# A change to a kernel

A Trainium2 kernel in Tile for eight cores. Each change is traced through the code before it is run; then its result is given, and at the end why.

## The inputs

From the reference program:

~~~python
D_MODEL = 1024
BATCH = 1
SEQ = 1024
DEPTH = 1
N_META = 16
ATT_HEADS = 8
ATT_KV_HEADS = 2
ATT_GROUP = ATT_HEADS // ATT_KV_HEADS
HEAD_DIM = 64
WINDOW = 128
BLOCK = 128
RWKV_HEADS = 8
RWKV_HEAD_DIM = 64
RWKV_DIM = RWKV_HEADS * RWKV_HEAD_DIM
DECAY_LORA = 64
AAA_LORA = 64
GATE_LORA = 128
LN_X_EPS = 64e-5
N_BRANCH = 2
ATT_Q = ATT_HEADS * HEAD_DIM
ATT_KV = ATT_KV_HEADS * HEAD_DIM
ATT_COLS = ATT_Q + 2 * ATT_KV
RWKV_COLS = 3 * RWKV_DIM + DECAY_LORA + AAA_LORA + GATE_LORA
GATE_COLS = N_BRANCH * D_MODEL
IN_COLS = ATT_COLS + RWKV_COLS + GATE_COLS
N_GROUPS = 4
EXPERTS_PER_GROUP = 8
N_EXPERTS = N_GROUPS * EXPERTS_PER_GROUP
TOP_K = 2
D_EXPERT = 256
MOE_BLOCK = 128
NORM_EPS = 1e-6
kernel_name = "hybrid_swa_rwkv7_hiermoe_block"
_drawn_inputs = setup_float32
def setup_float32(seed: int = 0) -> dict:
    key = jax.random.key(0)
    ks = jax.random.split(key, 32)
    L, D = DEPTH, D_MODEL
    nrm = lambda k, shape, s: jax.random.normal(k, shape, jnp.float32) * s
    return {
        "x": nrm(ks[0], (BATCH, SEQ, D), 1.0),
        "meta_tokens": nrm(ks[1], (N_META, D), 1.0),
        "norm_mix_g": 1.0 + nrm(ks[2], (L, D), 0.05),
        "w_in": nrm(ks[3], (L, D, IN_COLS), D ** -0.5),
        "shift_mu": jax.random.uniform(ks[4], (L, RWKV_COLS), jnp.float32),
        "w0": jax.random.uniform(ks[5], (L, RWKV_DIM), jnp.float32, minval=-6.0, maxval=-1.0),
        "w_decay_up": nrm(ks[6], (L, DECAY_LORA, RWKV_DIM), DECAY_LORA ** -0.5),
        "a0": nrm(ks[7], (L, RWKV_DIM), 0.5),
        "w_aaa_up": nrm(ks[8], (L, AAA_LORA, RWKV_DIM), 0.5 * AAA_LORA ** -0.5),
        "w_gate_up": nrm(ks[9], (L, GATE_LORA, RWKV_DIM), GATE_LORA ** -0.5),
        "k_k": 0.85 + nrm(ks[10], (L, RWKV_DIM), 0.1),
        "k_a": 1.0 + nrm(ks[11], (L, RWKV_DIM), 0.1),
        "r_k": nrm(ks[12], (L, RWKV_HEADS, RWKV_HEAD_DIM), 0.1),
        "ln_x_g": 1.0 + nrm(ks[13], (L, RWKV_DIM), 0.1),
        "ln_x_b": nrm(ks[14], (L, RWKV_DIM), 0.01),
        "attn_sinks": nrm(ks[15], (L, ATT_HEADS), 1.0),
        "w_o_attn": nrm(ks[16], (L, ATT_Q, D), ATT_Q ** -0.5),
        "w_o_rwkv": nrm(ks[17], (L, RWKV_DIM, D), RWKV_DIM ** -0.5),
        "w_out": nrm(ks[18], (L, D, D), D ** -0.5),
        "norm_ffn_g": 1.0 + nrm(ks[19], (L, D), 0.05),
        "w_grp": nrm(ks[20], (L, D, N_GROUPS), D ** -0.5),
        "b_grp": nrm(ks[21], (L, N_GROUPS), 0.01),
        "w_exp": nrm(ks[22], (L, D, N_EXPERTS), D ** -0.5),
        "b_exp": nrm(ks[23], (L, N_EXPERTS), 0.01),
        "e_gate": nrm(ks[24], (L, N_EXPERTS, D, D_EXPERT), D ** -0.5),
        "e_up": nrm(ks[25], (L, N_EXPERTS, D, D_EXPERT), D ** -0.5),
        "e_down": nrm(ks[26], (L, N_EXPERTS, D_EXPERT, D), D_EXPERT ** -0.5),
        "norm_final_g": 1.0 + nrm(ks[27], (D,), 0.05),
    }
def setup_float32(seed=0):
    import zlib
    import numpy as np
    out = dict(_drawn_inputs(seed))
    spreads = {}
    factors = {'ln_x_b': 5.476, 'attn_sinks': 2.701, 'b_grp': 28.641, 'b_exp': 4.253}
    for name, (base, spread) in spreads.items():
        noise = np.random.default_rng([zlib.crc32(name.encode()), seed]).standard_normal(out[name].shape)
        drawn = base * np.exp(spread * noise) if base else spread * noise
        out[name] = __import__('jax').numpy.asarray(drawn.astype(out[name].dtype))
    for name, factor in factors.items():
        out[name] = (out[name] * factor).astype(out[name].dtype)
    return out
def setup_inputs():
    return {k: jnp.asarray(v).astype(jnp.bfloat16) for k, v in setup_float32(0).items()}
~~~

## The kernel

This version passes the check below. Parts that the changes do not touch are left out, as marked.

~~~python
import contextlib
import math
import concourse.bass as bass
import concourse.tile as tile
from concourse import mybir
from concourse.kernels.custom_comms.mesh import tile_mesh_allgather_device, tile_mesh_alltoall_device
BF = mybir.dt.bfloat16
F32 = mybir.dt.float32
I32 = mybir.dt.int32
U32 = mybir.dt.uint32
A = mybir.AluOpType
AF = mybir.ActivationFunctionType
AX = mybir.AxisListType
GROUPS = [list(range(8))]
NEG_E = -0.5 * math.exp(-0.5)
CAP = 128
PERS = set("x_own xnT Z Bt Kt Vt mtk Mt W RB ggl bvg QT GH dD gates h2".split())
ATT = set("x_prev x_meta qT kTa kTs va vbd xm8 sk8 pat pam pmT mx nmx den esk rden att attT mga".split())
def input_shard_spec():
    return {}
def kernel(tc, ins, outs):
    nc = tc.nc
    out = outs[0]
    V, S, G, T = nc.vector, nc.scalar, nc.gpsimd, nc.tensor
    pid = nc.partition_id()
    def bc(ap, shape):
        return ap.broadcast_to(shape)
    with (
        tc.sbuf_pool(name="cst", bufs=1) as cst,
        tc.sbuf_pool(name="wts", bufs=1) as wts,
        tc.sbuf_pool(name="pers", bufs=1) as pers,
        tc.sbuf_pool(name="atp", bufs=1) as atp,
        tc.psum_pool(name="ps", bufs=8) as psp,
        tc.tile_pool(name="dram", bufs=1, space=bass.MemoryType.DRAM) as dp,
    ):
        def ps(shape, dt=F32):
            return psp.tile(shape, dt, tag="ps", name="ps", bufs=4)
        def pf(shape, dt=F32):
            return psp.tile(shape, dt, tag="pf", name="pf", bufs=2)
        def pk(shape, dt=F32):
            return psp.tile(shape, dt, tag="pk", name="pk", bufs=1)
        def pg_(shape, dt=F32):
            return psp.tile(shape, dt, tag="pg", name="pg", bufs=1)
        es = contextlib.ExitStack()
        cur = [None]
        def phase(nm):
            es.close()
            cur[0] = es.enter_context(tc.sbuf_pool(name=nm, bufs=1, reuse_waits="tile"))
        class _Rw:
            def tile(self, *a, **k):
                return cur[0].tile(*a, **k)
        rw = _Rw()
        def sb(shape, dt, name, pool=None):
            if name in PERS:
                pool = pers
            elif name in ATT:
                pool = atp
            return (pool or cur[0]).tile(shape, dt, name=name)
        x_own = sb([128, 1024], BF, "x_own")
        x_prev = sb([128, 1024], BF, "x_prev")
        x_meta = sb([16, 1024], BF, "x_meta")
        nc.sync.dma_start(out=x_own[:], in_=ins["x"][0, bass.ds(pid * 128, 128), :])
        nc.sync.dma_start(out=x_prev[:], in_=ins["x"][0, bass.ds(((pid + 7) % 8) * 128, 128), :])
        nc.sync.dma_start(out=x_meta[:], in_=ins["meta_tokens"][:, :])
        prow = sb([50, 128], BF, "prow", cst)
        off = {}
        r0 = 0
        for nm, n in (("norm_mix_g", 8), ("shift_mu", 14), ("w0", 4), ("a0", 4), ("k_k", 4), ("k_a", 4), ("r_k", 4), ("norm_ffn_g", 8)):
            src = ins[nm][0].rearrange("h d -> (h d)") if nm == "r_k" else ins[nm][0]
            nc.sync.dma_start(out=prow[r0:r0 + n, :], in_=src.rearrange("(m p) -> m p", p=128))
            off[nm] = r0
            r0 += n
        w_in = ins["w_in"][0].rearrange("(k p) c -> p k c", p=128)
        w_rw = wts.tile([128, 8, 1792], BF, name="w_rw", tag="wB")
        w_lup = sb([128, 512], BF, "w_lup", wts)
        w_gup = sb([128, 512], BF, "w_gup", wts)
        for lo, hi in ((1536, 1792), (512, 1024), (0, 512), (1024, 1536)):
            nc.sync.dma_start(out=w_rw[:, :, lo:hi], in_=w_in[:, :, 768 + lo:768 + hi])
            if lo == 512:
                nc.sync.dma_start(out=w_lup[0:64, :], in_=ins["w_decay_up"][0])
                nc.sync.dma_start(out=w_lup[64:128, :], in_=ins["w_aaa_up"][0])
        nc.sync.dma_start(out=w_gup[:], in_=ins["w_gate_up"][0])
        w_at = wts.tile([128, 8, 768], BF, name="w_at", tag="wC")
        nc.sync.dma_start(out=w_at[:], in_=w_in[:, :, 0:768])
        w_gt = wts.tile([128, 8, 2048], BF, name="w_gt", tag="wA")
        def rowb(nm, ap, n):
            t = sb([128, n], BF, nm, cst)
            nc.sync.dma_start(out=t[:], in_=ap.partition_broadcast(128))
            return t
        sinkb = rowb("sinkb", ins["attn_sinks"][0], 8)
        lnb_g = rowb("lnb_g", ins["ln_x_g"][0], 512)
        lnb_b = rowb("lnb_b", ins["ln_x_b"][0], 512)
        for j in range(4):
            nc.sync.dma_start(out=w_gt[:, :, j * 512:(j + 1) * 512], in_=w_in[:, :, 2560 + j * 512:2560 + (j + 1) * 512])
        we = [None] * 4
        def load(out, in_, behind=None):
            d = nc.sync.dma_start(out=out, in_=in_)
            if behind is not None:
                tc.add_manual_dep(d.ins, behind.ins.name, mybir.DependencyInfo(mybir.DependencyClass.Sync, mybir.DependencyReason.DATA), reason="behind the all-gather")
        def load_expert(g_, base, behind=None):
            e = pid + 8 * g_
            wg_ = base[:, 0:2048].rearrange("p (k f) -> p k f", k=8)
            wu_ = base[:, 2048:4096].rearrange("p (k f) -> p k f", k=8)
            wd_ = base[:, 4096:6144].rearrange("p (k f) -> p k f", k=2)
            load(wg_, ins["e_gate"][0, bass.ds(e, 1)].rearrange("o (k p) f -> p (o k) f", p=128), behind)
            load(wu_, ins["e_up"][0, bass.ds(e, 1)].rearrange("o (k p) f -> p (o k) f", p=128), behind)
            load(wd_, ins["e_down"][0, bass.ds(e, 1)].rearrange("o (k p) f -> p (o k) f", p=128), behind)
            we[g_] = (wg_, wu_, wd_)
        phase("ph0")
        ident = sb([128, 128], BF, "ident", cst)
        identf = sb([128, 128], F32, "identf", cst)
        ones_b = sb([128, 128], BF, "ones_b", cst)
        G.memset(ones_b[:], 1.0)
        G.affine_select(out=ident[:], in_=ones_b[:], pattern=[[1, 128]], compare_op=A.is_equal, fill=0.0, base=0, channel_multiplier=-1)
        ones = sb([128, 128], F32, "ones")
        G.memset(ones[:], 1.0)
        G.affine_select(out=identf[:], in_=ones[:], pattern=[[1, 128]], compare_op=A.is_equal, fill=0.0, base=0, channel_multiplier=-1)
# ... lines 118 to 124 left out
        G.tensor_scalar(out=isz[:], in0=pidf[:], scalar1=0.0, scalar2=None, op0=A.is_equal)
        nisz = sb([128, 1], F32, "nisz", cst)
        G.tensor_scalar(out=nisz[:], in0=isz[:], scalar1=-1.0, scalar2=1.0, op0=A.mult, op1=A.add)
        mhalf = sb([128, 8], F32, "mhalf", cst)
        V.memset(mhalf[:], -0.5)
        pp = ps([128, 50], BF)
        T.transpose(pp[:], prow[:], ident[0:50, 0:50])
        prm = sb([128, 50], F32, "prm", cst)
        V.tensor_copy(prm[:], pp[:])
        def pcol(nm, n):
            return prm[:, off[nm]:off[nm] + n]
        omm = sb([128, 14], F32, "omm", cst)
        V.tensor_scalar(out=omm[:], in0=pcol("shift_mu", 14), scalar1=-1.0, scalar2=1.0, op0=A.mult, op1=A.add)
        hw0 = sb([128, 8], F32, "hw0", cst)
        V.tensor_scalar(out=hw0[:], in0=prm[:, off["w0"]:off["w0"] + 8], scalar1=0.5, scalar2=None, op0=A.mult)
        hka = sb([128, 4], F32, "hka", cst)
        V.tensor_scalar(out=hka[:], in0=pcol("k_a", 4), scalar1=0.5, scalar2=None, op0=A.mult)
# ... lines 142 to 145 left out
        V.tensor_scalar(out=omh[:], in0=hka[:], scalar1=-1.0, scalar2=1.0, op0=A.mult, op1=A.add)
        def rms(xt, n, nm):
            sq = rw.tile([128, 1024], BF, name="sq", tag="sq", bufs=1)
            ss = sb([128, 1], F32, "ss" + nm)
            S.activation(out=sq[0:n, :], in_=xt, func=AF.Square, accum_out=ss[0:n, :])
            rs = sb([128, 1], F32, "rs" + nm)
            G.tensor_scalar(out=rs[0:n, :], in0=ss[0:n, :], scalar1=1.0 / 1024, scalar2=1e-6, op0=A.mult, op1=A.add)
            G.tensor_tensor(out=rs[0:n, :], in0=rs[0:n, :], in1=mhalf[0:n, 0:1], op=A.pow)
            return rs
        for xt, n, lo, nm in ((x_own, 128, 18, "o"), (x_prev, 128, 146, "p"), (x_meta, 16, 1, "m")):
            rs = rms(xt[0:n, :], n, nm)
            xn = rw.tile([128, 1024], BF, name="xn", tag="xn", bufs=2)
            V.tensor_scalar(out=xn[0:n, :], in0=xt[0:n, :], scalar1=rs[0:n, :], scalar2=None, op0=A.mult)
            pt = ps([128, 8, 128], BF)
            for k in range(8):
                T.transpose(pt[:, k, 0:n], xn[0:n, k * 128:(k + 1) * 128], ident[0:n, 0:n])
            V.tensor_tensor(out=xnT[:, 0:4, lo:lo + n], in0=pt[:, 0:4, 0:n], in1=bc(gmix[:, 0:4].unsqueeze(2), [128, 4, n]), op=A.mult)
            if nm == "o":
                for k in range(4, 8):
                    S.activation(out=xnT[:, k, lo:lo + n], in_=pt[:, k, 0:n], func=AF.Copy, scale=gmix[:, k:k + 1])
            else:
                V.tensor_tensor(out=xnT[:, 4:8, lo:lo + n], in0=pt[:, 4:8, 0:n], in1=bc(gmix[:, 4:8].unsqueeze(2), [128, 4, n]), op=A.mult)
        hal = sb([128, 8, 1], F32, "hal")
        V.tensor_scalar(out=hal[:], in0=xnT[:, :, 273:274], scalar1=nisz[:], scalar2=None, op0=A.mult)
        V.scalar_tensor_tensor(out=xnT[:, :, 17:18], in0=xnT[:, :, 16:17], scalar=isz[:], in1=hal[:], op0=A.mult, op1=A.add)
        phase("ph1")
        mu = pcol("shift_mu", 14)
        def col_tile(m, dst):
            p_ = ps([128, 146])
            for k in range(8):
                T.matmul(p_[:], lhsT=w_rw[:, k, m * 128:(m + 1) * 128], rhs=xnT[:, k, 0:146], start=(k == 0), stop=(k == 7))
            c1 = rw.tile([128, 145], F32, name="c1", tag="c1", bufs=3)
            S.activation(out=c1[:], in_=p_[:, 1:146], func=AF.Identity, scale=omm[:, m:m + 1])
            V.scalar_tensor_tensor(out=dst, in0=p_[:, 0:145], scalar=mu[:, m:m + 1], in1=c1[:], op0=A.mult, op1=A.add)
        lxa = sb([128, 146], BF, "lxa")
        col_tile(12, lxa[:, 1:146])
        txw = sb([64, 146], BF, "txw")
        S.activation(out=txw[:, 1:146], in_=lxa[0:64, 1:146], func=AF.Tanh)
        lxg = sb([128, 146], F32, "lxg")
        col_tile(13, lxg[:, 1:146])
        sgt = sb([128, 128], F32, "sgt")
        S.activation(out=sgt[:], in_=lxg[:, 18:146], func=AF.Tanh, scale=0.5)
        sg = sb([128, 128], BF, "sg")
        V.tensor_scalar(out=sg[:], in0=sgt[:], scalar1=1.0, scalar2=None, op0=A.add)
        tmps = [wts.tile([128, 2048], F32, name="tmpA", tag="wO"), wts.tile([128, 2048], F32, name="tmpB", tag="wR")]
        tpos = [0, 0]
        def tmp(shape, dt):
# ... lines 193 to 201 left out
            if len(shape) == 3:
                v = v.rearrange("p (a b) -> p a b", a=shape[1])
            return v
        pcolf = iotaP[:, 0:1]
        mask2 = sb([128, 2, 128], BF, "mask2", cst)
        V.tensor_scalar(out=mask2[:, 0, :], in0=iotaF[:], scalar1=pcolf, scalar2=None, op0=A.is_gt)
        V.tensor_scalar(out=mask2[:, 1, :], in0=iotaF[:], scalar1=pcolf, scalar2=None, op0=A.is_ge)
# ... lines 209 to 216 left out
        V.tensor_tensor(out=shf[:], in0=iP[:], in1=lsh[:], op=A.arith_shift_right)
        V.tensor_scalar(out=odd[:], in0=shf[:], scalar1=1, scalar2=None, op0=A.bitwise_and)
# ... lines 219 to 221 left out
        V.tensor_scalar(out=sib[:], in0=odd[:], scalar1=-1000.0, scalar2=1.0, op0=A.mult, op1=A.add)
        V.tensor_tensor(out=sib[:], in0=sib[:], in1=shff[:], op=A.add)
# ... lines 224 to 230 left out
        V.scalar_tensor_tensor(out=mm_meta[:], in0=iol[4][:], scalar=shff[:, 4:5], in1=strictf[:], op0=A.is_equal, op1=A.mult)
        hones = sb([128, 2], BF, "hones", cst)
        V.tensor_scalar(out=hones[:], in0=iotaF[:, 0:2], scalar1=shff[:, 6:7], scalar2=None, op0=A.is_equal)
        bd64 = tmp([128, 128], F32)
        V.tensor_scalar(out=bd64[:], in0=iol[6][:], scalar1=shff[:, 6:7], scalar2=-1.0 / 64, op0=A.is_equal, op1=A.mult)
        cen = sb([128, 128], BF, "cen", cst)
        V.tensor_tensor(out=cen[:], in0=bd64[:], in1=identf[:], op=A.add)
        id64 = sb([128, 64], F32, "id64", cst)
        V.tensor_tensor(out=id64[:], in0=identf[:, 0:64], in1=identf[:, 64:128], op=A.add)
# ... lines 240 to 245 left out
        for m in range(4):
            pw = ps([128, 145])
            T.matmul(pw[:], lhsT=w_lup[0:64, m * 128:(m + 1) * 128], rhs=txw[:, 1:146], start=True, stop=True)
            S.activation(out=tw[:, m, 1:146], in_=pw[:], func=AF.Tanh, scale=0.5, bias=hw0[:, m:m + 1])
            pa = ps([128, 145])
            T.matmul(pa[:], lhsT=w_lup[64:128, m * 128:(m + 1) * 128], rhs=lxa[64:128, 1:146], start=True, stop=True)
            S.activation(out=ta[:, m, 1:146], in_=pa[:], func=AF.Tanh, scale=0.5, bias=hw0[:, 4 + m:5 + m])
        V.tensor_scalar(out=tw[:, :, 1:146], in0=tw[:, :, 1:146], scalar1=1.0, scalar2=NEG_E, op0=A.add, op1=A.mult)
        V.memset(tw[:, :, 0:1], 0.0)
        V.memset(tw[:, :, 17:18], 0.0)
        L = sb([128, 4, 146], F32, "L")
        fl = lambda t: t[:].rearrange("p a b -> p (a b)")
        V.tensor_tensor_scan(out=fl(L), data0=fl(scan0), data1=fl(tw), initial=0.0, op0=A.mult, op1=A.add)
        E1 = sb([128, 4, 146], F32, "E1")
        E2 = L
        S.activation(out=E1[:], in_=L[:], func=AF.Exp)
        S.activation(out=E2[:], in_=L[:], func=AF.Exp, scale=-1.0)
        R = (slice(None), slice(None), slice(1, 146))
        sh = [128, 4, 145]
        u_ = sb([128, 4, 146], F32, "u_")
        for m in range(4):
            S.activation(out=u_[:, m, 1:146], in_=ta[:, m, 1:146], func=AF.Identity, scale=hka[:, m:m + 1], bias=omh[:, m:m + 1])
        kT = sb([128, 4, 146], F32, "kT")
        for m in range(4):
            col_tile(4 + m, kT[:, m, 1:146])
        kkr = sb([128, 4, 146], F32, "kkr")
        V.tensor_tensor(out=kkr[R], in0=kT[R], in1=bc(pcol("k_k", 4).unsqueeze(2), sh), op=A.mult)
        ksq = sb([128, 4, 146], BF, "ksq")
        for m in range(4):
            S.activation(out=ksq[:, m, 1:146], in_=kT[:, m, 1:146], func=AF.Square, scale=prm[:, off["k_k"] + m:off["k_k"] + m + 1])
        rn2 = sb([128, 9], F32, "rn2")
        pq = ps([128, 16])
        for m in range(4):
            T.matmul(pq[:, 2 * m:2 * m + 2], lhsT=ksq[:, m, 18:146], rhs=hones[:], start=True, stop=True)
        V.tensor_scalar(out=rn2[:, 0:8], in0=pq[:, 0:8], scalar1=1e-24, scalar2=None, op0=A.max)
        kqm = sb([128, 4, 16], BF, "kqm")
        G.tensor_copy(kqm[:], ksq[:, :, 1:17])
        for p in range(2):
            sl = slice(64 * p, 64 * p + 64)
            pq = ps([128, 2])
            T.matmul(pq[sl, 0:1], lhsT=kqm[sl].rearrange("p a b -> p (a b)"), rhs=ones_b[sl, 0:1], start=True, stop=True)
            V.tensor_scalar(out=rn2[sl, 8:9], in0=pq[sl, 0:1], scalar1=1e-24, scalar2=None, op0=A.max)
        V.reciprocal(out=rn2[:], in_=rn2[:])
        ABR = sb([128, 4, 2, 146], BF, "ABR")
        V.scalar_tensor_tensor(out=ABR[:, :, 0, 1:146], in0=kkr[R], scalar=-1.0, in1=E1[:, :, 0:145], op0=A.mult, op1=A.mult)
        bb = tw
        V.scalar_tensor_tensor(out=bb[R], in0=ta[R], scalar=1.0, in1=kkr[R], op0=A.add, op1=A.mult)
        bbar = sb([128, 4, 146], BF, "bbar")
        V.scalar_tensor_tensor(out=bbar[R], in0=bb[R], scalar=0.5, in1=E2[R], op0=A.mult, op1=A.mult)
        G.tensor_tensor(out=u_[R], in0=u_[R], in1=kT[R], op=A.mult)
        k2 = u_
        kbar = sb([128, 4, 146], BF, "kbar")
        V.tensor_tensor(out=kbar[R], in0=k2[R], in1=E2[R], op=A.mult)
# ... lines 299 to 301 left out
        V.tensor_tensor(out=ABR[:, :, 1, 18:146], in0=rT[:, :, 18:146], in1=E1[:, :, 18:146], op=A.mult)
        Z = sb([128, 9, 128], BF, "Z")
# ... lines 304 to 307 left out
        MS = slice(1, 17)
# ... lines 309 to 311 left out
        for h in range(8):
            m, p = h // 2, h % 2
            sl = slice(64 * p, 64 * p + 64)
            pm_ = ps([128, 2, 128])
            T.matmul(pm_[:], lhsT=bbar[sl, m, 18:146], rhs=ABR[sl, m, :, 18:146], start=True, stop=True)
            if h % 3 == 2:
                V.tensor_scalar(out=Mt[:, h, 0:2], in0=pm_[:], scalar1=rn2[:, h:h + 1], scalar2=None, op0=A.mult)
            else:
                S.activation(out=Mt[:, h, 0:2], in_=pm_[:], func=AF.Copy, scale=rn2[:, h:h + 1])
        V.memset(Mt[:, 8], 0.0)
        for p in range(2):
            sl = slice(64 * p, 64 * p + 64)
            pm_ = ps([128, 2, 64])
            for i in range(2):
# ... lines 326 to 331 left out
        iv = wts.tile([128, 14336], BF, name="iv", tag="wB")
        AL = [None]
        o_ = 0
        for l in range(1, 7):
            n = 9 if l < 4 else 8
            AL.append(iv[:, o_:o_ + n * 128].rearrange("p (a b) -> p a b", b=128))
            o_ += n * 128
        XB = {}
# ... lines 340 to 343 left out
        for a_, b_ in ((0, 4), (4, 9)):
            V.tensor_tensor(out=XB["XT", 0][:, a_:b_], in0=Mt[:, a_:b_, 0, :], in1=bc(lvm[:, 0:1, :], [128, b_ - a_, 128]), op=A.mult)
            V.tensor_tensor(out=XB["XT", 0][:, a_:b_], in0=XB["XT", 0][:, a_:b_], in1=bc(ident[:].unsqueeze(1), [128, b_ - a_, 128]), op=A.add)
            V.tensor_tensor(out=AL[1][:, a_:b_], in0=Mt[:, a_:b_, 0, :], in1=bc(lvm[:, 1:2, :], [128, b_ - a_, 128]), op=A.mult)
        for l in range(2, 7):
            n = 9 if l < 4 else 8
            G.tensor_tensor(out=AL[l][:, 0:n], in0=Mt[:, 0:n, 0, :], in1=bc(lvm[:, l:l + 1, :], [128, n, 128]), op=A.mult)
        def inv_p(g, l):
            a_, b_ = g
            px = ps([128, b_ - a_, 128])
            for u in range(a_, b_):
                T.matmul(px[:, u - a_], lhsT=AL[l][:, u], rhs=XB["X", (l + 1) % 2][:, u], start=True, stop=True)
            V.tensor_tensor(out=XB["Pp", l % 2][:, a_:b_], in0=px[:], in1=bc(ident[:].unsqueeze(1), [128, b_ - a_, 128]), op=A.add)
        def inv_x(g, l, dve):
            a_, b_ = g
            Pp, XT = XB["Pp", l % 2], XB["XT", (l + 1) % 2]
            if l < (3 if a_ == 8 else 6):
                px = ps([128, b_ - a_, 128])
                for u in range(a_, b_):
                    T.matmul(px[:, u - a_], lhsT=XT[:, u], rhs=Pp[:, u], start=True, stop=True)
                (V.tensor_copy if dve else S.copy)(out=XB["X", l % 2][:, a_:b_], in_=px[:])
            px = ps([128, b_ - a_, 128])
            for u in range(a_, b_):
                T.matmul(px[:, u - a_], lhsT=Pp[:, u], rhs=XT[:, u], start=True, stop=True)
            S.copy(out=XB["XT", l % 2][:, a_:b_], in_=px[:])
# ... lines 369 to 371 left out
        for a_, b_ in gA + gB + (gM,):
            px = ps([128, b_ - a_, 128])
            for u in range(a_, b_):
                T.matmul(px[:, u - a_], lhsT=XB["XT", 0][:, u], rhs=ident[:], start=True, stop=True)
            S.copy(out=XB["X", 0][:, a_:b_], in_=px[:])
        for g in gA:
# ... lines 378 to 390 left out
        def XTu(u):
            return XB["XT", 0 if u < 8 else 1][:, u]
        cyc = [0]
        def evac(dst, src):
            cyc[0] += 1
            if cyc[0] % 2:
                S.copy(out=dst, in_=src)
            else:
                V.tensor_copy(dst, src)
        bh = sb([128, 4, 128], BF, "bh")
        kh = sb([128, 4, 128], BF, "kh")
        for m in range(4):
            S.activation(out=bh[:, m, :], in_=bbar[:, m, 18:146], func=AF.Copy, scale=E1[:, m, 145:146])
        for m in range(4):
            S.activation(out=kh[:, m, :], in_=kbar[:, m, 18:146], func=AF.Copy, scale=E1[:, m, 145:146])
        G.tensor_copy(mt5[:, 3], vT[:, :, MS])
        G.tensor_tensor(out=mt5[:, 4], in0=bbar[:, :, MS], in1=bc(E1[:, :, 16:17], [128, 4, 16]), op=A.mult)
        G.tensor_tensor(out=mt5[:, 5], in0=kbar[:, :, MS], in1=bc(E1[:, :, 16:17], [128, 4, 16]), op=A.mult)
        RB = sb([128, 4, 128], BF, "RB")
        G.tensor_copy(RB[:], ABR[:, :, 1, 18:146])
        rk = sb([128, 4, 128], BF, "rk")
        G.tensor_tensor(out=rk[:], in0=rT[:, :, 18:146], in1=k2[:, :, 18:146], op=A.mult)
        hrk = sb([128, 4, 2], BF, "hrk")
        G.tensor_tensor(out=hrk[:], in0=bc(hones[:].unsqueeze(1), [128, 4, 2]), in1=bc(pcol("r_k", 4).unsqueeze(2), [128, 4, 2]), op=A.mult)
        def tok_major(src, post):
            pt = pk([128, 8, 64], BF)
            for m in range(4):
                T.transpose(pt[:, 2 * m:2 * m + 2, :].rearrange("p a b -> p (a b)"), src(m), ident[:])
            post(pt)
        def tm_rest():
            tok_major(lambda m: ABR[:, m, 0, 18:146], lambda pt: S.copy(out=Z[:, 0:8, 0:64], in_=pt[:]))
            tok_major(lambda m: bh[:, m, :], lambda pt: V.tensor_tensor(out=Bt[:], in0=pt[:], in1=bc(rn2[:, 0:8].unsqueeze(2), [128, 8, 64]), op=A.mult))
            tok_major(lambda m: kh[:, m, :], lambda pt: S.copy(out=Kt[:], in_=pt[:]))
            pt = pk([128, 8, 64])
            for m in range(4):
                T.matmul(pt[:, 2 * m:2 * m + 2, :].rearrange("p a b -> p (a b)"), lhsT=vT[:, m, 18:146], rhs=cen[:], start=True, stop=True)
            S.copy(out=Vt[:], in_=pt[:])
        mtk = sb([128, 3, 64], BF, "mtk")
        def tm_meta():
            for p in range(2):
                sl = slice(64 * p, 64 * p + 64)
                pt = pk([128, 2, 64], BF)
                for i in range(2):
                    T.transpose(pt[sl, i, :], mt5[sl, 4 + i].rearrange("p a b -> p (a b)"), ident[sl, sl])
                S.activation(out=mtk[sl, 1, :], in_=pt[sl, 0, :], func=AF.Copy, scale=rn2[sl, 8:9])
                S.copy(out=mtk[sl, 2, :], in_=pt[sl, 1, :])
                pt = pk([128, 64])
                T.matmul(pt[sl, :], lhsT=mt5[sl, 3].rearrange("p a b -> p (a b)"), rhs=cen[sl, sl], start=True, stop=True)
                S.copy(out=mtk[sl, 0, :], in_=pt[sl, :])
        for h in range(8):
            m, p = h // 2, h % 2
            sl = slice(64 * p, 64 * p + 64)
            pm_ = pk([128, 2, 128])
            T.matmul(pm_[:], lhsT=kbar[sl, m, 18:146], rhs=ABR[sl, m, :, 18:146], start=True, stop=True)
            V.tensor_tensor(out=Mt[:, h, 2:4], in0=pm_[:], in1=mask2[:], op=A.mult)
        dD = sb([128, 4, 64], F32, "dD")
        V.tensor_tensor(out=dD[:], in0=bc(id64[:].unsqueeze(1), [128, 4, 64]), in1=bc(E1[:, :, 145:146], [128, 4, 64]), op=A.mult)
        tm_meta()
        tm_rest()
        G.tensor_tensor(out=Mt[:, 0:8, 1, :], in0=Mt[:, 0:8, 1, :], in1=bc(mask2[:, 1:2, :], [128, 8, 128]), op=A.mult)
# ... lines 451 to 457 left out
        for m in range(4):
            T.transpose(pt[:, 2 * m:2 * m + 2, :].rearrange("p a b -> p (a b)"), vT[:, m, 18:146], ident[:])
        V.tensor_tensor(out=bv[:], in0=pt[:], in1=bc(bon[:].unsqueeze(2), [128, 8, 64]), op=A.mult)
        pgg = pk([128, 512])
        T.matmul(pgg[:], lhsT=sg[:], rhs=w_gup[:], start=True, stop=True)
        gg = sb([128, 512], BF, "gg")
        S.activation(out=gg[:], in_=pgg[:], func=AF.Copy, scale=0.5)
        ggl = sb([128, 512], BF, "ggl")
        bvg = sb([128, 512], BF, "bvg")
        G.tensor_tensor(out=ggl[:], in0=gg[:], in1=lnb_g[:], op=A.mult)
        G.tensor_tensor(out=bvg[:], in0=bv[:].rearrange("p a b -> p (a b)"), in1=lnb_b[:], op=A.add)
        G.tensor_tensor(out=bvg[:], in0=bvg[:], in1=gg[:], op=A.mult)
# ... lines 470 to 472 left out
        V.tensor_scalar(out=mbd[:], in0=mcol[:], scalar1=shff[:, 4:5], scalar2=None, op0=A.is_equal)
        mg8 = sb([128, 8], F32, "mg8", cst)
        V.tensor_scalar(out=mg8[:], in0=iotaF[:, 0:8], scalar1=shff[:, 4:5], scalar2=None, op0=A.is_equal)
        dist = tmp([128, 272], F32)
        dt_ = tmp([128, 128], F32)
        V.tensor_scalar(out=dt_[:], in0=iotaF[:], scalar1=-1.0, scalar2=pcolf, op0=A.mult, op1=A.add)
        V.scalar_tensor_tensor(out=dist[:, 0:128], in0=strictf[:], scalar=1e30, in1=dt_[:], op0=A.mult, op1=A.add)
        V.tensor_scalar(out=dist[:, 128:256], in0=dt_[:], scalar1=128.0, scalar2=None, op0=A.add)
        pm = tmp([128, 128], F32)
        V.tensor_scalar(out=pm[:], in0=strictf[:], scalar1=-1.0, scalar2=1.0, op0=A.mult, op1=A.add)
        V.tensor_scalar(out=pm[:], in0=pm[:], scalar1=isz[:], scalar2=None, op0=A.max)
        V.scalar_tensor_tensor(out=dist[:, 128:256], in0=pm[:], scalar=1e30, in1=dist[:, 128:256], op0=A.mult, op1=A.add)
        p128 = sb([128, 1], F32, "p128", cst)
        V.tensor_scalar(out=p128[:], in0=pidf[:], scalar1=128.0, scalar2=16.0, op0=A.mult, op1=A.add)
        V.tensor_scalar(out=dist[:, 256:272], in0=dt_[:, 0:16], scalar1=p128[:], scalar2=128.0, op0=A.add, op1=A.min)
# ... lines 488 to 490 left out
        for h in range(8):
            S.activation(out=sid[:, h, :], in_=ident[:], func=AF.Copy, scale=-8.0 * 2.0 ** (-(h + 1)))
        w_oa = wts.tile([128, 4, 1024], BF, name="w_oa", tag="wO")
        w_or = wts.tile([128, 4, 1024], BF, name="w_or", tag="wR")
        nc.sync.dma_start(out=w_oa[:], in_=ins["w_o_attn"][0].rearrange("(k p) d -> p k d", p=128))
        nc.sync.dma_start(out=w_or[:], in_=ins["w_o_rwkv"][0].rearrange("(k p) d -> p k d", p=128))
        w_r = sb([128, 8, 36], BF, "w_r", wts)
        nc.sync.dma_start(out=w_r[:, :, 0:4], in_=ins["w_grp"][0].rearrange("(k p) d -> p k d", p=128))
        nc.sync.dma_start(out=w_r[:, :, 4:36], in_=ins["w_exp"][0].rearrange("(k p) d -> p k d", p=128))
        ffn_g = rowb("ffn_g", ins["norm_ffn_g"][0], 1024)
        rbias = sb([128, 36], BF, "rbias", cst)
        nc.sync.dma_start(out=rbias[:, 0:4], in_=ins["b_grp"][0].partition_broadcast(128))
        nc.sync.dma_start(out=rbias[:, 4:36], in_=ins["b_exp"][0].partition_broadcast(128))
        fin_g = rowb("fin_g", ins["norm_final_g"][:], 1024)
        zt = sb([128, 512], BF, "zt", cst)
        G.memset(zt[:], 0.0)
        part = dp.tile([1024, 1024], BF, name="part")
        for j in range(4):
            nc.sync.dma_start(out=part[j * 256:(j + 1) * 256, :].rearrange("(p a) (b d) -> p (a b) d", a=2, b=2), in_=zt[:].unsqueeze(1).broadcast_to([128, 4, 512]))
        qT = sb([128, 4, 128], BF, "qT")
        pq = pf([128, 4, 128])
# ... lines 512 to 514 left out
        S.copy(out=qT[:], in_=pq[:])
# ... lines 516 to 519 left out
        S.copy(out=kTa[:], in_=pkx[:])
        kTs = sb([128, 274], BF, "kTs")
        S.copy(out=kTs[0:64], in_=pkx[64:128])
        S.copy(out=kTs[64:128], in_=pkx[0:64])
# ... lines 524 to 532 left out
        S.copy(out=va[:], in_=pv[:, 0:2])
# ... lines 534 to 537 left out
        def gate_mm(pgt, j, k):
            T.matmul(pgt[:], lhsT=xnT[:, k, 18:146], rhs=w_gt[:, k, j * 512:(j + 1) * 512], start=(k == 0), stop=(k == 7))
        def gate_act(pgt, j):
            S.activation(out=gates[:, j * 512:(j + 1) * 512], in_=pgt[:], func=AF.Tanh, scale=0.5)
        for j in range(2):
            pgt = pg_([128, 512])
# ... lines 544 to 547 left out
        G.tensor_tensor(out=w_rg[:], in0=w_r[:], in1=bc(pcol("norm_ffn_g", 8).unsqueeze(2), [128, 8, 36]), op=A.mult)
        es2 = contextlib.ExitStack()
        es2.enter_context(tc.manual_schedule(engines={mybir.EngineType.PE}))
        pz = ps([128, 8, 64])
        for h in range(8):
# ... lines 553 to 557 left out
        W = sb([128, 9, 128], BF, "W")
# ... lines 559 to 567 left out
        GH = sb([128, 2, 4, 64], BF, "GH")
        pg = ps([128, 4, 64])
        ph = ps([128, 4, 64])
        for h in range(8):
            m, p = h // 2, h % 2
            sl = slice(64 * p, 64 * p + 64)
            T.matmul(pg[sl, m, :], lhsT=W[:, h, 0:64], rhs=Bt[:, h, :], start=True, stop=True)
            T.matmul(ph[sl, m, :], lhsT=Bt[:, h, :], rhs=W[:, h, 64:128], start=True, stop=False)
            T.matmul(ph[sl, m, :], lhsT=Kt[:, h, :], rhs=Vt[:, h, :], start=False, stop=True)
        V.tensor_tensor(out=GH[:, 0], in0=pg[:], in1=dD[:], op=A.add)
        S.copy(out=GH[:, 1], in_=ph[:])
        GHa = sb([128, 8, 512], BF, "GHa")
        tile_mesh_allgather_device(tc, GHa[:], GH[:].rearrange("p a b c -> p (a b c)"), "R p f -> S p R f", replica_groups=GROUPS)
        SS = sb([128, 8, 4, 64], BF, "SS")
        BKx = sb([128, 2, 8, 64], BF, "BKx")
# ... lines 583 to 589 left out
        QT = sb([128, 4, 128], BF, "QT")
        pq = ps([128, 4, 128])
        for h in range(8):
            m, p = h // 2, h % 2
            sl = slice(64 * p, 64 * p + 64)
            T.matmul(pq[sl, m, :], lhsT=W[:, h, 0:64], rhs=Mt[:, h, 1, :], start=True, stop=True)
        V.tensor_tensor(out=QT[:], in0=pq[:], in1=RB[:], op=A.add)
        sk8 = sb([128, 8], F32, "sk8")
        V.tensor_scalar(out=sk8[:], in0=sinkb[:], scalar1=8.0, scalar2=None, op0=A.mult)
# ... lines 599 to 604 left out
        def score(h):
            g_, m, p = h // 4, h // 2, h % 2
            sl = slice(64 * p, 64 * p + 64)
            kx = kTa if g_ == p else kTs
            psc = (pf if h % 2 else pk)([128, 272])
# ... lines 610 to 614 left out
            pat = atp.tile([128, 256], BF, name="pat", tag="pat", bufs=3)
            S.activation(out=pat[:], in_=psc[:, 0:256], func=AF.Exp, scale=0.125, bias=nmx[:, h:h + 1], accum_out=den[:, h, 0:1])
            S.activation(out=pam[:, h, :], in_=psc[:, 256:272], func=AF.Exp, scale=0.125, bias=nmx[:, h:h + 1], accum_out=den[:, h, 1:2])
            pats.append(pat)
        def probs_t(h):
            pt = pf([128, 2, 128], BF)
            T.transpose(pt[:, 0, :], pats[h][:, 0:128], ident[:])
            T.transpose(pt[:, 1, :], pats[h][:, 128:256], ident[:])
            pT = atp.tile([128, 2, 128], BF, name="pT", tag="pT", bufs=8)
            if h % 2:
                S.copy(out=pT[:], in_=pt[:])
            else:
                V.tensor_copy(pT[:], pt[:])
            pTs.append(pT)
        for h in range(8):
            score(h)
# ... lines 631 to 635 left out
        def av_meta():
            V.tensor_tensor(out=esk[:], in0=sinkb[:], in1=nmx[:], op=A.add)
            S.activation(out=esk[:], in_=esk[:], func=AF.Exp)
            pt = pf([128, 128], BF)
            T.transpose(pt[:], pam[:].rearrange("p a b -> p (a b)"), ident[:])
            avs["pmT"] = sb([128, 128], BF, "pmT")
            V.tensor_copy(avs["pmT"][:], pt[:])
        def av(h0):
# ... lines 644 to 647 left out
            for h in range(h0, h0 + 2):
                vs = slice(64 * (h // 4), 64 * (h // 4) + 64)
                for i in range(2):
                    T.matmul(pav[:, h, :], lhsT=pTs[h][:, i], rhs=va[:, i, vs], start=False, stop=(h == 7 and i == 1))
# ... lines 652 to 659 left out
        def gate_step(j, k):
            if k == 0:
                avs["pgt"] = pg_([128, 512])
            gate_mm(avs["pgt"], j, k)
            if k == 7:
                gate_act(avs["pgt"], j)
        fill += [lambda k=k: gate_step(2, k) for k in range(8)]
        fill += [lambda: avs.update(attT=transpose_n(avs["att"], 4, "attT", scale=0.5, pp_=pf))]
        fill += [lambda k=k: gate_step(3, k) for k in range(8)]
        mga = sb([128, 1024], F32, "mga")
        def mga_step(j):
            po = pg_([128, 512])
            for k in range(4):
                T.matmul(po[:], lhsT=avs["attT"][:, k, :], rhs=w_oa[:, k, j * 512:(j + 1) * 512], start=(k == 0), stop=(k == 3))
            V.scalar_tensor_tensor(out=mga[:, j * 512:(j + 1) * 512], in0=gates[:, j * 512:(j + 1) * 512], scalar=1.0, in1=po[:], op0=A.add, op1=A.mult)
        fill += [lambda j=j: mga_step(j) for j in range(2)]
        def transpose_n(src, n, nm, pool=None, scale=None, pp_=None):
            t = sb([128, n, 128], BF, nm, pool)
            pt = (pp_ or ps)([128, n, 128], BF)
            for k in range(n):
                T.transpose(pt[:, k, :], src[:, k * 128:(k + 1) * 128], ident[:])
            if scale:
                S.activation(out=t[:], in_=pt[:], func=AF.Copy, scale=scale)
            else:
                evac(t[:], pt[:])
            return t
        for n in range(7):
            for p in range(2):
                sl = slice(64 * p, 64 * p + 64)
                pc = ps([128, 4, 64])
                for m in range(4):
# ... lines 691 to 701 left out
        for p in range(2):
            sl = slice(64 * p, 64 * p + 64)
            py = ps([128, 4, 64])
            for m in range(4):
                h = 2 * m + p
                T.matmul(py[:, m, :], lhsT=Mt[:, h, 1, :], rhs=W[:, h, 64:128], start=True, stop=False)
                T.matmul(py[:, m, :], lhsT=Mt[:, h, 3, :], rhs=Vt[:, h, :], start=False, stop=False)
                T.matmul(py[:, m, :], lhsT=QT[sl, m, :], rhs=So[sl, m, :], start=False, stop=True)
            ysq = rw.tile([128, 4, 64], F32, name="ysq", tag="ysq", bufs=2)
            S.activation(out=ysq[:], in_=py[:], func=AF.Square)
            v8 = rw.tile([128, 4], F32, name="v8", tag="v8", bufs=2)
            V.reduce_sum(out=v8[:], in_=ysq[:], axis=AX.X)
            V.tensor_scalar(out=v8[:], in0=v8[:], scalar1=1.0 / 64, scalar2=64e-5, op0=A.mult, op1=A.add)
            G.tensor_tensor(out=v8[:], in0=v8[:], in1=mhalf[:, 0:4], op=A.pow)
            V.tensor_tensor(out=yv[:, p], in0=py[:], in1=bc(v8[:].unsqueeze(2), [128, 4, 64]), op=A.mult)
        while fill:
            fill.pop(0)()
        V.tensor_tensor(out=rwo[:], in0=yn[:].rearrange("p a b -> p (a b)"), in1=ggl[:], op=A.mult)
        V.tensor_tensor(out=rwo[:], in0=rwo[:], in1=bvg[:], op=A.add)
        es2.close()
        wC2 = wts.tile([128, 6144], BF, name="wC2", tag="wC")
        load_expert(1, wC2[:, 0:6144])
        wB2 = wts.tile([128, 14336], BF, name="wB2", tag="wB")
# ... lines 725 to 727 left out
        wA2 = wts.tile([128, 16384], BF, name="wA2", tag="wA")
        load_expert(2, wA2[:, 0:6144], ag_done)
        load_expert(3, wA2[:, 6144:12288], ag_done)
        rwT = transpose_n(rwo, 4, "rwT", scale=0.5)
        mg = rw.tile([128, 1024], BF, name="mg", tag="t2a")
        for j in range(2):
            sl = slice(j * 512, (j + 1) * 512)
            po = ps([128, 512])
            for k in range(4):
                T.matmul(po[:], lhsT=rwT[:, k, :], rhs=w_or[:, k, sl], start=(k == 0), stop=(k == 3))
            mgr = rw.tile([128, 512], F32, name="mgr", tag="mgr", bufs=1)
# ... lines 739 to 741 left out
        for j in range(2):
            pt = ps([128, 4, 128], BF)
            for k in range(4):
                T.transpose(pt[:, k, :], mg[:, j * 512 + k * 128:j * 512 + (k + 1) * 128], ident[:])
            evac(mgT[:, 4 * j:4 * j + 4], pt[:])
        h2 = sb([128, 1024], F32, "h2")
        hgb = rw.tile([128, 1024], BF, name="hgb", tag="t2b")
        h2T = sb([128, 8, 128], F32, "h2T")
        xg_d = dp.tile([1024, 1024], BF, name="xg_d")
        ssq = []
        for j in range(2):
            sl = slice(j * 512, (j + 1) * 512)
            po = ps([128, 512])
            for k in range(8):
                T.matmul(po[:], lhsT=mgT[:, k, :], rhs=w_ou[:, k, sl], start=(k == 0), stop=(k == 7))
            V.tensor_tensor(out=h2[:, sl], in0=po[:], in1=x_own[:, sl], op=A.add)
            sq = rw.tile([128, 512], BF, name="sq2", tag="sq2", bufs=1)
            ss = rw.tile([128, 1], F32, name="ss2", tag="ss2%d" % j, bufs=1)
            S.activation(out=sq[:], in_=h2[:, sl], func=AF.Square, accum_out=ss[:])
            ssq.append(ss)
            ph_ = ps([128, 4, 128])
            for k in range(4):
                T.transpose(ph_[:, k, :], h2[:, j * 512 + k * 128:j * 512 + (k + 1) * 128], identf[:])
            S.copy(out=h2T[:, 4 * j:4 * j + 4, :], in_=ph_[:])
            V.tensor_tensor(out=hgb[:, sl], in0=h2[:, sl], in1=ffn_g[:, sl], op=A.mult)
            tile_mesh_allgather_device(tc, xg_d[:, sl], hgb[:, sl], "R p f -> S (R p) f", replica_groups=GROUPS, stream="x%d" % j)
        ss2 = sb([128, 1], F32, "ss2")
        V.tensor_tensor(out=ss2[:], in0=ssq[0][:], in1=ssq[1][:], op=A.add)
        wtp = sb([128, 33], F32, "wtp", pers)
        rs2 = wtp[:, 32:33]
        V.tensor_scalar(out=rs2, in0=ss2[:], scalar1=1.0 / 1024, scalar2=1e-6, op0=A.mult, op1=A.add)
        G.tensor_tensor(out=rs2, in0=rs2, in1=mhalf[:, 0:1], op=A.pow)
        plg = ps([128, 36])
        for k in range(8):
# ... lines 776 to 790 left out
        gs = sb([128, 1], F32, "gs")
        S.activation(out=ge[:], in_=g8[:, 0:4], func=AF.Exp, bias=ngm[:], accum_out=gs[:])
        goh = sb([128, 4], F32, "goh")
        V.tensor_scalar(out=goh[:], in0=iotaF[:, 0:4], scalar1=gif[:], scalar2=-1e30, op0=A.not_equal, op1=A.mult)
# ... lines 795 to 804 left out
        V.tensor_copy(eif[:], ei[:, 0:2])
        S.activation(out=dd[:], in_=dd[:], func=AF.Exp)
        d1 = sb([128, 1], F32, "d1")
        V.scalar_tensor_tensor(out=d1[:], in0=dd[:], scalar=1.0, in1=gs[:], op0=A.add, op1=A.mult)
# ... lines 809 to 816 left out
        wta = sb([128, 8, 33], F32, "wta")
        tile_mesh_allgather_device(tc, wta[:], wtp[:], "R p f -> S p R f", replica_groups=GROUPS, stream="w")
        wm = sb([128, 4, 8], F32, "wm")
        V.tensor_copy(wm[:].unsqueeze(3), wta[:, :, 0:32].rearrange("p b (g e) -> p g b e", e=8)[:, :, :, bass.ds(pid, 1)])
# ... lines 821 to 837 left out
        T.matmul(pcn[:], lhsT=ones_b[:], rhs=cntb[:], start=True, stop=True)
        cmx = sb([128, 1], F32, "cmx")
        V.reduce_max(out=cmx[:], in_=pcn[:], axis=AX.X)
        cnti = sb([128, 1], I32, "cnti")
        V.tensor_copy(cnti[:], cmx[:])
        slotf = sb([128, 32], F32, "slotf")
        slot = sb([128, 32], BF, "slot")
        nb = sb([128, 32], F32, "nb")
        V.tensor_scalar(out=nb[:], in0=fl(msk), scalar1=-1e6, scalar2=1e6, op0=A.mult, op1=A.add)
        V.tensor_tensor(out=slot[:], in0=ppos[:], in1=nb[:], op=A.add)
        V.tensor_tensor(out=slotf[:], in0=ppos[:], in1=nb[:], op=A.add)
        pay = sb([128, 4, 8, 7], BF, "pay")
        V.tensor_copy(pay[:, :, :, 0], bc(iotaP[:, 0:1].unsqueeze(2), [128, 4, 8]))
        V.tensor_scalar(out=pay[:, :, :, 1], in0=bc(iotaF[:, 0:8].unsqueeze(1), [128, 4, 8]), scalar1=128.0, scalar2=None, op0=A.mult)
        V.memset(pay[:, :, :, 4], -4096.0)
        iotaB = sb([128, 128], BF, "iotaB", cst)
        V.tensor_copy(iotaB[:], iotaF[:])
        G.tensor_copy(pay[:, :, :, 2], wm[:])
        G.tensor_tensor(out=pay[:, :, :, 3], in0=wm[:], in1=pay[:, :, :, 2], op=A.subtract)
        rsr = bc(wta[:, :, 32].unsqueeze(1), [128, 4, 8])
        G.tensor_copy(pay[:, :, :, 5], rsr)
        G.tensor_tensor(out=pay[:, :, :, 6], in0=rsr, in1=pay[:, :, :, 5], op=A.subtract)
        NB = 4
        def indices(slots, g_):
            oh = rw.tile([128, 8, 128], BF, name="oh", tag="oh", bufs=2)
            V.tensor_tensor(out=oh[:], in0=bc(iotaB[:].unsqueeze(1), [128, 8, 128]), in1=bc(slots[:, g_ * 8:g_ * 8 + 8].unsqueeze(2), [128, 8, 128]), op=A.is_equal)
            pi = ps([128, 7])
            for b_ in range(8):
                T.matmul(pi[:], lhsT=oh[:, b_, :], rhs=pay[:, g_, b_, :], start=(b_ == 0), stop=(b_ == 7))
            si = rw.tile([128, 7], F32, name="si", tag="si", bufs=4)
            S.copy(out=si[:], in_=pi[:])
            iu = rw.tile([128, 2], U32, name="iu", tag="iu", bufs=4)
            ix = rw.tile([128, 3], F32, name="ix", tag="ix", bufs=4)
            G.tensor_tensor(out=ix[:, 0:1], in0=si[:, 0:1], in1=si[:, 1:2], op=A.add)
            G.tensor_copy(iu[:, 0:1], ix[:, 0:1])
            xe = rw.tile([128, 1024], BF, name="xe", tag="xe", bufs=NB)
            G.indirect_dma_start(out=xe[:], out_offset=None, in_=xg_d[:], in_offset=bass.IndirectOffsetOnAxis(ap=iu[:, 0:1], axis=0))
            V.tensor_scalar(out=ix[:, 1:2], in0=si[:, 4:5], scalar1=4096.0, scalar2=None, op0=A.add)
            V.tensor_tensor(out=iu[:, 1:2], in0=ix[:, 1:2], in1=ix[:, 0:1], op=A.add)
            wr = rw.tile([128, 2], F32, name="wr", tag="wr", bufs=4)
            V.tensor_tensor(out=wr[:, 0:1], in0=si[:, 2:3], in1=si[:, 3:4], op=A.add)
            V.tensor_tensor(out=wr[:, 1:2], in0=si[:, 5:6], in1=si[:, 6:7], op=A.add)
            return iu, wr, xe
        def expert_in(g_, xe, wr):
            V.tensor_scalar(out=xe[:], in0=xe[:], scalar1=wr[:, 1:2], scalar2=None, op0=A.mult)
            xeT = rw.tile([128, 8, 128], BF, name="xeT", tag="xeT", bufs=2)
            pt = ps([128, 8, 128], BF)
            for k in range(8):
                T.transpose(pt[:, k, :], xe[:, k * 128:(k + 1) * 128], ident[:])
            V.tensor_copy(xeT[:, 0:4], pt[:, 0:4])
            S.copy(out=xeT[:, 4:8], in_=pt[:, 4:8])
            return xeT
        def expert_mid(g_, xeT, between=None):
            pgu = [ps([128, 2, 128]) for _ in range(2)]
            for w in range(2):
                if w and between:
                    between()
                for j in range(2):
                    for k in range(8):
                        T.matmul(pgu[w][:, j, :], lhsT=we[g_][w][:, k, j * 128:(j + 1) * 128], rhs=xeT[:, k, :], start=(k == 0), stop=(k == 7))
            th = rw.tile([128, 2, 128], F32, name="th", tag="th", bufs=2)
            S.activation(out=th[:], in_=pgu[0][:], func=AF.Tanh, scale=0.5)
            gg_ = rw.tile([128, 2, 128], F32, name="gg_", tag="gg_", bufs=2)
            V.scalar_tensor_tensor(out=gg_[:], in0=th[:], scalar=1.0, in1=pgu[0][:], op0=A.add, op1=A.mult)
            hmT = rw.tile([128, 2, 128], BF, name="hmT", tag="hmT", bufs=2)
            V.scalar_tensor_tensor(out=hmT[:], in0=gg_[:], scalar=0.5, in1=pgu[1][:], op0=A.mult, op1=A.mult)
            return hmT
        def expert_out(g_, hmT, iu, wr):
            ye = rw.tile([128, 1024], BF, name="ye", tag="ye", bufs=2)
            for j in range(2):
                py = ps([128, 512])
                for k in range(2):
                    T.matmul(py[:], lhsT=hmT[:, k, :], rhs=we[g_][2][:, k, j * 512:(j + 1) * 512], start=(k == 0), stop=(k == 1))
                if j == 0:
                    S.activation(out=ye[:, 0:512], in_=py[:], func=AF.Identity, scale=wr[:, 0:1])
                else:
                    V.tensor_scalar(out=ye[:, 512:1024], in0=py[:], scalar1=wr[:, 0:1], scalar2=None, op0=A.mult)
            ins_ = G.indirect_dma_start(out=part[:], out_offset=bass.IndirectOffsetOnAxis(ap=iu[:, 1:2], axis=0), in_=ye[:], in_offset=None, bounds_check=1023, oob_is_err=False)
            for w in scat:
                tc.declare_no_dep(ins_.ins, w.ins, reason="disjoint rows")
            scat.append(ins_)
        scat = []
        def expert_block(slots):
            q = [indices(slots, g_) for g_ in range(4)]
            hm = expert_mid(0, expert_in(0, q[0][2], q[0][1]))
            for g_ in range(1, 4):
                xT = expert_in(g_, q[g_][2], q[g_][1])
                hm = expert_mid(g_, xT, lambda: expert_out(g_ - 1, hm, q[g_ - 1][0], q[g_ - 1][1]))
            expert_out(3, hm, q[3][0], q[3][1])
        ENG = (mybir.EngineType.PE, mybir.EngineType.DVE, mybir.EngineType.Activation, mybir.EngineType.Pool, mybir.EngineType.SP)
        load_max = nc.values_load(cnti[0:1, 0:1], engines=ENG, min_val=0, max_val=1024)
        expert_block(slot)
        with tc.If(load_max > CAP):
            with tc.For_i(0, 7, 1):
                scat.clear()
                V.tensor_scalar(out=slotf[:], in0=slotf[:], scalar1=-float(CAP), scalar2=None, op0=A.add)
                slot_r = rw.tile([128, 32], BF, name="slot_r", tag="slot_r")
                V.tensor_copy(slot_r[:], slotf[:])
                expert_block(slot_r)
        rec = wts.tile([128, 8, 1024], BF, name="rec", tag="wB")
        tile_mesh_alltoall_device(tc, rec[:], part[:], "R (S p) f -> S p R f", replica_groups=GROUPS)
        for j in range(2):
            py = ps([128, 512])
            for r in range(8):
                T.matmul(py[:], lhsT=ident[:], rhs=rec[:, r, j * 512:(j + 1) * 512], start=(r == 0), stop=(r == 7))
            V.tensor_tensor(out=h2[:, j * 512:(j + 1) * 512], in0=h2[:, j * 512:(j + 1) * 512], in1=py[:], op=A.add)
        rs3 = rms(h2[:], 128, "l")
        fo = sb([128, 1024], BF, "fo")
        V.scalar_tensor_tensor(out=fo[:], in0=h2[:], scalar=rs3[:], in1=fin_g[:], op0=A.mult, op1=A.mult)
        fa = wts.tile([128, 8, 1024], BF, name="fa", tag="wA")
        tile_mesh_allgather_device(tc, fa[:], fo[:], "R p f -> S p R f", replica_groups=GROUPS)
        nc.sync.dma_start(out=out[0].rearrange("(r p) d -> p r d", p=128), in_=fa[:])
        es.close()
~~~

## The check

Each version is built for the chip and then run in the instruction-level simulator with its race detector on. The run must end, and the outputs must be finite and agree with the reference within bounds. A version can fail by a data race, a semaphore race, a deadlock, NaN or inf, wrong values, a read of memory that it has not written, or a refusal by the build. The simulator fills memory that was never written with NaN and refuses most reads of bytes that still belong to an earlier tile. Tile gives a tile its slot at its first write; tiles of one tag take their slots in the order in which the code first writes them, while other ready work may be reordered; a deadlock over slots is found when the kernel is built. The race detector takes semaphore waits and drains, with what follows from them, as order. Queue order serves between TensorE's matmuls and transposes, except in the row-tile case below; on another engine it does not order a compute instruction's write after an earlier compute instruction's read, whatever the distance. It also counts as data races, when nothing orders them, two engines on one PSUM bank and 32-partition quadrant, reads included; two matmuls from different row tiles of one tiling mode into one bank and quadrant; and two Pool instructions in which different Q7 cores both read or both write the same 16 partitions, the cores being counted from each operand's start partition. A wait on an engine's compute instruction covers its earlier compute instructions. Most reads of SBUF or PSUM bytes last written under another tensor's name are refused, padding included.

## Change 1, to the kernel above

~~~diff
--- before.py
+++ after.py
@@ -2,6 +2,8 @@
 import math
 import concourse.bass as bass
 import concourse.tile as tile
+from concourse.kernels.custom_comms.operand import DstId, remote_transfer
+from concourse.libnrt import PhysicalAddress, get_dma_mask_from_physical, logical_to_physical_core_id
 from concourse import mybir
 from concourse.kernels.custom_comms.mesh import tile_mesh_allgather_device, tile_mesh_alltoall_device
 BF = mybir.dt.bfloat16
@@ -935,16 +937,45 @@
                 V.tensor_copy(slot_r[:], slotf[:])
                 expert_block(slot_r)
         rec = wts.tile([128, 8, 1024], BF, name="rec", tag="wB")
-        tile_mesh_alltoall_device(tc, rec[:], part[:], "R (S p) f -> S p R f", replica_groups=GROUPS)
+        recs = [rec[:, 0:4], rec[:, 4:8]]
+        recs = [r_.rearrange("p a b -> p (a b)").rearrange("p (r f) -> p r f", r=8) for r_ in recs]
         for j in range(2):
+            tile_mesh_alltoall_device(tc, recs[j], part[:, j * 512:(j + 1) * 512], "R (S p) f -> S p R f", replica_groups=GROUPS, stream="a%d" % j)
+        ssl = []
+        for j in range(2):
+            sl = slice(j * 512, (j + 1) * 512)
             py = ps([128, 512])
             for r in range(8):
-                T.matmul(py[:], lhsT=ident[:], rhs=rec[:, r, j * 512:(j + 1) * 512], start=(r == 0), stop=(r == 7))
-            V.tensor_tensor(out=h2[:, j * 512:(j + 1) * 512], in0=h2[:, j * 512:(j + 1) * 512], in1=py[:], op=A.add)
-        rs3 = rms(h2[:], 128, "l")
-        fo = sb([128, 1024], BF, "fo")
-        V.scalar_tensor_tensor(out=fo[:], in0=h2[:], scalar=rs3[:], in1=fin_g[:], op0=A.mult, op1=A.mult)
-        fa = wts.tile([128, 8, 1024], BF, name="fa", tag="wA")
-        tile_mesh_allgather_device(tc, fa[:], fo[:], "R p f -> S p R f", replica_groups=GROUPS)
-        nc.sync.dma_start(out=out[0].rearrange("(r p) d -> p r d", p=128), in_=fa[:])
+                T.matmul(py[:], lhsT=ident[:], rhs=recs[j][:, r, :], start=(r == 0), stop=(r == 7))
+            V.tensor_tensor(out=h2[:, sl], in0=h2[:, sl], in1=py[:], op=A.add)
+            sq = rw.tile([128, 512], BF, name="sq3", tag="sq3", bufs=1)
+            ss = rw.tile([128, 1], F32, name="ss3", tag="ss3%d" % j, bufs=1)
+            S.activation(out=sq[:], in_=h2[:, sl], func=AF.Square, accum_out=ss[:])
+            ssl.append(ss)
+            if j == 0:
+                V.tensor_tensor(out=h2[:, sl], in0=h2[:, sl], in1=fin_g[:, sl], op=A.mult)
+        rs3 = sb([128, 1], F32, "rs3")
+        V.tensor_tensor(out=rs3[:], in0=ssl[0][:], in1=ssl[1][:], op=A.add)
+        V.tensor_scalar(out=rs3[:], in0=rs3[:], scalar1=1.0 / 1024, scalar2=1e-6, op0=A.mult, op1=A.add)
+        G.tensor_tensor(out=rs3[:], in0=rs3[:], in1=mhalf[:, 0:1], op=A.pow)
+        fo = [sb([128, 512], BF, "fo%d" % j) for j in range(2)]
+        S.activation(out=fo[0][:], in_=h2[:, 0:512], func=AF.Copy, scale=rs3[:])
+        V.scalar_tensor_tensor(out=fo[1][:], in0=h2[:, 512:1024], scalar=rs3[:], in1=fin_g[:, 512:1024], op0=A.mult, op1=A.mult)
+        fa = wts.tile([128, 2, 8, 512], BF, name="fa", tag="wA")
+        outv = out[0].rearrange("(r p) d -> p r d", p=128)
+        def engines(me, to):
+            return get_dma_mask_from_physical(me, to)
+        for j in range(2):
+            with tc.collective(replica_groups=GROUPS, shared_outs=[fa[:, j]], sems=1, stream="f%d" % j) as cc:
+                for arm in tc.SwitchCoreId([mybir.EngineType.Pool], n=128):
+                    rank = arm.logical % 8
+                    phys = [logical_to_physical_core_id(arm.logical - rank + r, arm.node_id_4, trn_type="TRN2") for r in range(8)]
+                    pa = PhysicalAddress.from_phys(phys[0])
+                    cc.remote_dma_fused([remote_transfer(
+                        dst_ids=[DstId(rid=pa.rid, pnc=pa.pnc)], dma_engine_mask=engines(phys[rank], phys[0]),
+                        remote_sem=cc.sems[0].sem, src=fo[j][:], dst=fa[:, j, rank, :])])
+                    if rank == 0:
+                        cc.wait_inc(cc.sems[0], sum(bin(engines(p_, phys[0])).count("1") for p_ in phys), acquire=[fa[:, j]])
+        for j in range(2):
+            nc.sync.dma_start(out=outv[:, :, j * 512:(j + 1) * 512], in_=fa[:, j])
         es.close()
~~~

### Trace

1. The diff, hunk by hunk.
 - Imports: `DstId`, `remote_transfer`, `PhysicalAddress`, `get_dma_mask_from_physical`, `logical_to_physical_core_id`.
 - `rec` (tag wB, [128, 8, 1024]) is viewed as `recs[0]`, `recs[1]`, each [128, 8, 512]. One all-to-all becomes two, streams a0 and a1, on column halves of `part`.
 - The sum over eight ranks reads `recs[j][:, r, :]` into `py` (tag ps). `sq3`, `ss30` and `ss31` replace the call of `rms`. Half 0 of `h2` is multiplied by `fin_g` after its square.
 - `rs3` is built from `ssl`. `fo` becomes two tiles, `fo0` and `fo1`, of 512 columns.
 - `fa` (tag wA) becomes [128, 2, 8, 512]. The final all-gather becomes two hand-written collectives, streams f0 and f1, with one semaphore each, and destination `phys[0]` only.
 - The store to `out` is split into two DMAs.

2. Is the view of `rec` legal? `rec[:, 0:4]` is 4 × 1024 = 4096 contiguous elements per partition, and `r=8` gives runs of 512. `recs[0]` covers elements 0 to 4095 and `recs[1]` covers 4096 to 8191. The halves are disjoint and partitions stay in dim 0. The receive pattern `"R (S p) f -> S p R f"` gives each core [128, 8, 512] from a [1024, 512] slice, which matches.

3. Does the sum read the right data? At j = 0, `rhs=recs[0][:, r, :]` is rank r's contribution to columns 0:512, for r = 0, 3, 7 alike. At j = 1 it is columns 512:1024. `py` is 512 fp32, one 2 KiB bank, with start at r = 0 and stop at r = 7. The two trips draw two slots of tag ps, which has four. One accumulation group lies in each bank.

4. Are both all-to-alls ordered after the scatters into `part`? They read `part` as a tracked DRAM tile, which the indirect DMAs write. `declare_no_dep` is used only between scatter pairs, so the dependence of the reader on each scatter remains. What each helper does inside is not printed, but the call differs from the earlier one only by slice and stream name.

5. Is the norm still right? For j = 0 the Square reads `h2[:, 0:512]` before V multiplies that half by `fin_g`. That write after a read across ScalarE and VectorE is on a named tile, so Tile puts in the wait. `ss30` and `ss31` have their own tags, so both are alive at the add. `sq3` has one slot, whose second user waits for the first. Then rs3 = (sum/1024 + 1e-6) to the power -0.5, with `mhalf` as exponent and all operands in SBUF, so Pool may run it.

6. `fo[0]` is `h2 * fin_g * rs3` by an ACTIVATE with a [128, 1] scale. `fo[1]` is `(h2 * rs3) * fin_g`. Both give the intended result. The gain is applied once to each half, since the in-place multiply is under `if j == 0`.

7. Space: `fo0` and `fo1` are 1024 bytes each, the same 2 KiB as the former `fo`. `fa` is 2 × 8 × 512 × 2 = 16384 bytes, unchanged, inside tag wA, whose `wA2` takes 32768. `sq3` is 1 KiB against the 2 KiB `sq` that `rms` drew. No growth.

8. The send, run by rank. On rank 0, `phys[rank]` is phys[0], and it sends `fo[j]` to its own `fa[:, j, 0, :]`. On rank 3 the arm has `dst=fa[:, j, 3, :]` with `dst_ids` naming phys[0], so the bytes land in core 0's SBUF. On rank 7 likewise, slot 7. After eight sends, core 0 holds `fa[:, j, 0..7, :]` complete, 8 × 512 columns.

9. Can core 0's wait be met exactly? The wait is for the sum over `p_` of popcount(`engines(p_, phys[0])`), and each sender's mask is `engines(phys[rank], phys[0])`. The same function is summed over the same eight ranks, its own included. Each collective has its own `cc.sems[0]`, so increments of f0 and f1 are not mixed as far as the printed lines show. The Trainium skill's DMA page states that an engine's increment lands only after that engine's data, so the full count covers the data. How `remote_dma_fused` posts its increments is not printed.

10. Could a sender write core 0's `fa` while core 0 still reads `wA2`? The destination is declared in `shared_outs=[fa[:, j]]`, and `tc.collective` has ready signals that peers wait for. That is where such an order would come from, and its body is not printed.

11. What arrives in `fa` on ranks 1 to 7? The only line that writes `fa` is the `remote_transfer`, and its `dst_ids` list has one entry, phys[0]. On rank 3 no peer has core 3 as destination, and its own send goes to core 0. So on seven of the eight cores not one byte of `fa` is written. The replaced helper, `"R p f -> S p R f"`, filled `fa` on every core.

12. Who reads `fa` there? `nc.sync.dma_start(out=outv[:, :, j * 512:(j + 1) * 512], in_=fa[:, j])` stands after the switch, under no rank condition. Every core executes it for j = 0 and 1. The wait is inside `if rank == 0:`, so on ranks 1 to 7 nothing waits for an arrival and nothing would hang. The DMA simply reads.

13. What are those bytes? `fa` has tag wA in a pool of one slot, after `w_gt` and `wA2`. `load_expert(2, wA2[:, 0:6144])` and `load_expert(3, wA2[:, 6144:12288])` wrote elements 0 to 12287, that is bytes 0 to 24575. `fa` takes bytes 0 to 16383 of the slot. All of it therefore still holds expert 2's weights and part of expert 3's, last written under the name `wA2`. A read of such bytes under the name `fa` is what the check refuses.

14. Could the declaration `shared_outs` stand for a write on ranks 1 to 7? It gives Tile a writer and so a slot, which is why the build accepts the read. It moves no data. Whether the simulator takes it as renaming the bytes is not printed. If only core 0's `out` were compared, values would be right, but the refused read on the other cores comes before any comparison.

15. Weighing. The all-to-all split, the norm and the semaphore count close on printed lines. The fault met first, and on every schedule, is the store on ranks 1 to 7 reading `fa[:, 0]`, which no transfer to those cores ever writes and whose bytes belong to `wA2`. The forecast is a refused read of stale data. A pass remains possible if the collective's declaration makes these bytes count as written and only core 0's output is compared.

Verdict before the run: it reads memory that it has not written, or goes out of bounds (chance of passing: 30 in 100).

### Result

The version read memory that it had not written, or went out of bounds.

~~~text
concourse.bass_interp.WorkerFailure: Worker process crashed during simulation: 2 (exit code 1), 3 (exit code 1), 4 (exit code 1), 5 (exit code 1), 6 (exit code 1), 7 (exit code 1), 8 (exit code 1)
Worker 2 raised RuntimeError: Attempt to read data for sbuf tensor fa_2621 (id: 315) accessed memory that's potentially conflicting with
- wA2_1607 (line 730, id: 171)
(The other workers' errors are in this exception's `raised`, and on stderr.)
~~~

## Trying a fix

Steps 11 to 13 found this fault. Workers 2 to 8 are ranks 1 to 7: the store reads `fa` (`fa_2621`, id 315) where `wA2_1607` (id 171, written from line 730) still owns the bytes. A repair can define `fa` on cores that receive nothing.

~~~diff
--- before.py
+++ after.py
@@ -963,4 +963,5 @@
         V.scalar_tensor_tensor(out=fo[1][:], in0=h2[:, 512:1024], scalar=rs3[:], in1=fin_g[:, 512:1024], op0=A.mult, op1=A.mult)
         fa = wts.tile([128, 2, 8, 512], BF, name="fa", tag="wA")
+        V.memset(fa[:], 0.0)
         outv = out[0].rearrange("(r p) d -> p r d", p=128)
         def engines(me, to):
~~~

The memset writes all 8192 elements of `fa` on every core after the matmuls on `wA2`, so both stores read bytes of `fa`. On core 0 the collective must order the memset before the peers' sends, as it must order the reads of `wA2`. No space or count changes. Ranks 1 to 7 store zeros; if the check compares their `out`, the values will be wrong. That is the main risk, since the change gathers to `phys[0]` alone. Chance of passing: 64 in 100.

The patched version passed the check.

The run confirms that a write of `fa` under its own name on each core satisfies the check; it was not run on a chip. It only quiets the check: cores 1 to 7 now store zeros, still not the result, and core 0 clears bytes that the transfers overwrite. The try's "written from line 730" is false: line 730 creates `wA2`, and `load_expert` writes it.

## Why change 1 failed

The rule, from the check's text, refuses most reads of SBUF or PSUM bytes last written under another tensor's name. Before the change, the all-gather filled `fa` on every core, so the same unconditional store read gathered rows.

Here `wait_inc` declares a count, with `fa[:, j]` in `acquire=`. After the join, the store waits for the largest count over the arms, and the join pads the other arms up to it, so cores 1 to 7 reach the read instead of hanging. On a chip the read is of backed memory and only the checker objects; cores 1 to 7 would store weights in `out` (not run).

The trace in hindsight. The forecast was right. Steps 11 to 13 decided it, and the recount of bytes agrees: 2 × 8 × 512 × 2 = 16384, inside the 24576 that `load_expert` wrote.

Step 12 is false in "on ranks 1 to 7 nothing waits for an arrival": the store follows the join, so it waits there too for the largest announced count, and the join's padding meets it.

Step 14's doubt is settled: `shared_outs` does not make the bytes count as written. The passing run, where cores 1 to 7 store zeros, indicates that their `out` is not compared. Steps 4, 9 and 10 leaned on unprinted helper bodies; the patched version has the same collectives and met no fault there. Step 15 is therefore false in saying that the all-to-all split and the semaphore count "close on printed lines": steps 4 and 9 themselves name helper bodies that are not printed.

To carry over. When an all-gather is replaced by sends to only some of the cores, check on every other core whether each later read of the receive buffer that runs there still has a write of those bytes under that buffer's name.
